# A change to a kernel

A Trainium2 kernel in raw Bass for eight cores. Each change is traced through the code before it is run; then its result is given, and at the end why.

## The inputs

From the reference program:

~~~python
D_MODEL = 1024
BATCH = 8
SEQ = 2048
DEPTH = 1
HEAD_DIM = 64
ATTN_HEADS = 8
DILATION_GROUPS = ((128, 1), (512, 4), (2048, 16))
N_GROUPS = len(DILATION_GROUPS)
ATTN_WIDTH = ATTN_HEADS * HEAD_DIM
QKV_WIDTH = N_GROUPS * ATTN_WIDTH
BLOCK = 128
ROPE_THETA = 10000.0
NEG_INF = -1e30
SSM_GROUP = 16
SSM_GROUPS = 32
SSM_WIDTH = SSM_GROUP * SSM_GROUPS
SSM_STATE = 64
DT_MIN = 1e-3
DT_MAX = 1e-1
N_BRANCH = 2
IN_WIDTH = 3 * QKV_WIDTH + SSM_WIDTH + N_BRANCH * D_MODEL
D_FF = -(-(8 * D_MODEL) // (3 * 256)) * 256
DN_ALPHA = (2.0 * DEPTH) ** 0.25
DN_BETA = (8.0 * DEPTH) ** -0.25
LN_EPS = 1e-5
def setup_inputs(seed: int = 0) -> dict:
    key = jax.random.key(seed)
    ks = jax.random.split(key, 24)
    f32 = jnp.float32
    L = DEPTH
    def nrm(k, shape, scale):
        return jax.random.normal(k, shape, f32) * scale
    x = jax.random.normal(ks[0], (BATCH, SEQ, D_MODEL), f32)
    w_in = nrm(ks[1], (L, D_MODEL, IN_WIDTH), D_MODEL ** -0.5)
    b_gate = nrm(ks[2], (L, N_BRANCH, D_MODEL), 0.02)
    w_attn_br = nrm(ks[3], (L, ATTN_WIDTH, D_MODEL), ATTN_WIDTH ** -0.5)
    w_ssm_br = nrm(ks[4], (L, SSM_WIDTH, D_MODEL), SSM_WIDTH ** -0.5)
    w_out = nrm(ks[5], (L, D_MODEL, D_MODEL), DN_BETA * D_MODEL ** -0.5)
    ssm_a_re = -0.5 + nrm(ks[6], (L, SSM_GROUPS, SSM_STATE), 0.01)
    ssm_a_im = (math.pi * jnp.arange(SSM_STATE, dtype=f32))[None, None, :] + nrm(ks[7], (L, SSM_GROUPS, SSM_STATE), 0.01)
    ssm_log_dt = jax.random.uniform(ks[8], (L, SSM_GROUPS), f32, math.log(DT_MIN), math.log(DT_MAX))
    ssm_b_re = nrm(ks[9], (L, SSM_GROUPS, SSM_STATE, SSM_GROUP), (2 * SSM_GROUP) ** -0.5)
    ssm_b_im = nrm(ks[10], (L, SSM_GROUPS, SSM_STATE, SSM_GROUP), (2 * SSM_GROUP) ** -0.5)
    ssm_c_re = nrm(ks[11], (L, SSM_GROUPS, SSM_GROUP, SSM_STATE), SSM_STATE ** -0.5)
    ssm_c_im = nrm(ks[12], (L, SSM_GROUPS, SSM_GROUP, SSM_STATE), SSM_STATE ** -0.5)
    ssm_d = nrm(ks[13], (L, SSM_WIDTH), 1.0)
    w_glu = nrm(ks[14], (L, SSM_WIDTH, 2 * SSM_WIDTH), SSM_WIDTH ** -0.5)
    ln1_g = 1.0 + nrm(ks[15], (L, D_MODEL), 0.02)
    ln1_b = nrm(ks[16], (L, D_MODEL), 0.02)
    w_ff_gate = nrm(ks[17], (L, D_MODEL, D_FF), D_MODEL ** -0.5)
    w_ff_up = nrm(ks[18], (L, D_MODEL, D_FF), D_MODEL ** -0.5)
    w_ff_down = nrm(ks[19], (L, D_FF, D_MODEL), DN_BETA * D_FF ** -0.5)
    ln2_g = 1.0 + nrm(ks[20], (L, D_MODEL), 0.02)
    ln2_b = nrm(ks[21], (L, D_MODEL), 0.02)
    return {"x": x, "w_in": w_in, "b_gate": b_gate, "w_attn_br": w_attn_br,
            "w_ssm_br": w_ssm_br, "w_out": w_out, "ssm_a_re": ssm_a_re,
            "ssm_a_im": ssm_a_im, "ssm_log_dt": ssm_log_dt, "ssm_b_re": ssm_b_re,
            "ssm_b_im": ssm_b_im, "ssm_c_re": ssm_c_re, "ssm_c_im": ssm_c_im,
            "ssm_d": ssm_d, "w_glu": w_glu, "ln1_g": ln1_g, "ln1_b": ln1_b,
            "w_ff_gate": w_ff_gate, "w_ff_up": w_ff_up, "w_ff_down": w_ff_down,
            "ln2_g": ln2_g, "ln2_b": ln2_b}
~~~

## The kernel

This version passes the check below. Parts that the changes do not touch are left out, as marked.

~~~python
import math
from contextlib import ExitStack
import numpy as np
import concourse.bass as bass
import concourse.mybir as mybir
from concourse.bass_utils import run_bass_kernel_spmd
F32 = mybir.dt.float32
BF16 = mybir.dt.bfloat16
I32 = mybir.dt.int32
AF = mybir.ActivationFunctionType
ALU = mybir.AluOpType
S_LEN = 2048
D = 1024
# ... lines 14 to 23 left out
def _consts():
    c = {}
    c["ident"] = np.eye(128, dtype=np.float32)
    half = 32
# ... lines 28 to 38 left out
def build_program():
    nc = bass.Bass("TRN2", target_bir_lowering=False)
    def din(name, shape, dt=F32):
        return nc.dram_tensor(name, list(shape), dt, kind="ExternalInput").ap()
# ... lines 43 to 59 left out
    w_fd_d = din("w_ff_down", [128, 22, D])
    out_d = nc.dram_tensor("out", [S_LEN, D], F32, kind="ExternalOutput").ap()
    hscr = nc.dram_tensor("hscr", [S_LEN, D], F32, kind="Internal").ap()
    mscr = nc.dram_tensor("mscr", [4, 128, 5, 2048], BF16, kind="Internal").ap()
    escr = nc.dram_tensor("escr", [4, 128, 2, 1024], F32, kind="Internal").ap()
    gtb = nc.dram_tensor("gtb", [8, 128, NKT, 2, 128], BF16, kind="Internal").ap()
    ffb = nc.dram_tensor("ffb", [11, 128, NKT, 2, 256], BF16, kind="Internal").ap()
    brb = nc.dram_tensor("brb", [128, 20, 1024], BF16, kind="Internal").ap()
    fdb = nc.dram_tensor("fdb", [128, 22, D], BF16, kind="Internal").ap()
    kscr = nc.dram_tensor("kscr", [32, 16, KROW], BF16, kind="Internal").ap()
    def at(name, word, shape, dt):
        return nc.alloc_sbuf_tensor_at(name, list(shape), dt, offset=SBUF0 + 4 * word)
    class Arena:
        def __init__(self, word):
            self.word = word
        def take(self, name, shape, dt):
            n = 1
            for v in shape[1:]:
                n *= v
            t = at(name, self.word, shape, dt)
            self.word += n // 2 if dt == BF16 else n
            assert SBUF0 + 4 * self.word <= 229368, name
            return t
    fixed = Arena(0)
    xT = fixed.take("xT", [128, NKT, S_LEN], BF16)
    ident = fixed.take("ident", [128, 128], BF16)
# ... lines 86 to 89 left out
    A0 = fixed.word
# ... lines 91 to 94 left out
    YgT = at("YgT", A0 + 4096, [128, 4, 4, 512], BF16)
    ar = Arena(A0 + 4096)
# ... lines 97 to 101 left out
    WB = [ar.take("WB%d" % i, [128, NKT, 768], BF16) for i in range(2)]
# ... lines 103 to 109 left out
    ECB = [at("ECB%d" % i, A0 + 2048 * i, [128, 2, 1024], F32) for i in range(2)]
    xin = [at("xin%d" % i, A0 + 37888 + 512 * i, [128, D], BF16) for i in range(8)]
# ... lines 112 to 114 left out
    W1B = [at("W1B%d" % i, A0 + 12288 + 1024 * i, [128, 2048], BF16) for i in range(2)]
    WDB = [at("WDB%d" % i, A0 + 14336 + 1024 * i, [128, 2048], BF16) for i in range(2)]
    GX = at("GX", A0 + 16384, [128, 2048], F32)
    GX2 = at("GX2", A0 + 29696, [128, 2048], F32)
    PEX, PTU, PKI = (at(nm, A0 + 16384 + 544 * i, [128, 32, 17], F32) for i, nm in enumerate(("PEX", "PTU", "PKI")))
# ... lines 120 to 125 left out
    ULB = [at("ULB%d" % i, A0 + 2048 + 512 * i, [128, 1024], BF16) for i in range(4)]
    KSB = at("KSB", A0 + 31744, [128, 4, 2, KROW], BF16)
    ar = Arena(A0 + 41984)
    X2 = ar.take("X2", [128, 32, 16], F32)
# ... lines 130 to 169 stand in the diff
    PSALL = es.enter_context(nc.psum_tensor("ps", [128, 8, 512], F32))
    PS = [PSALL[:, i, :] for i in range(8)]
    def sem(name):
        return es.enter_context(nc.semaphore(name))
    def sems(name, n):
        return [sem("%s%d" % (name, i)) for i in range(n)]
    d_ident, d_ssmc, d_rope = sem("d_ident"), sem("d_ssmc"), sem("d_rope")
    d_xin = sems("d_xin", 8)
    d_wqkv = sems("d_wqkv", 2)
    d_wu, d_wv0 = sem("d_wu"), sem("d_wv0")
# ... lines 180 to 187 stand in the diff
    d_xj, d_hs, d_out, d_hj = sems("d_xj", 2), sems("d_hs", 4), sems("d_out", 2), sems("d_hj", 2)
    p_xt, a_xev = sem("p_xt"), sem("a_xev")
    g_vones = sem("g_vones")
    p_proj, v_rmul, v_q, g_q = sem("p_proj"), sem("v_rmul"), sem("v_q"), sem("g_q")
    p_v, a_vev = sem("p_v"), sem("a_vev")
    p_qk, a_exp, g_sel, p_pv, v_acc = sem("p_qk"), sem("a_exp"), sem("g_sel"), sem("p_pv"), sem("v_acc")
    a_nln, a_nexp, v_norm = sem("a_nln"), sem("a_nexp"), sem("v_norm")
    v_gen, a_gen = sem("v_gen"), sem("a_gen")
    p_u, a_uev, p_ul, a_ul = sem("p_u"), sem("a_uev"), sem("p_ul"), sem("a_ul")
# ... lines 197 to 203 stand in the diff
    p_wo, v_res, v_st, a_sq, v_nb, a_ln, v_lg, g_lb = (sem("p_wo"), sem("v_res"), sem("v_st"), sem("a_sq"),
                                                       sem("v_nb"), sem("a_ln"), sem("v_lg"), sem("g_lb"))
    a_hb, p_ht, v_ht = sem("a_hb"), sem("p_ht"), sem("v_ht")
    p_ff, a_sg, v_at, p_dn = sem("p_ff"), sem("a_sg"), sem("v_at"), sem("p_dn")
# ... lines 208 to 214 left out
    for it in range(6):
        for blk in range(16):
            count += len(key_blocks(it, blk))
# ... lines 218 to 223 stand in the diff
    def chunks(t, n):
        return t.rearrange("p (k c) -> p k c", k=n)
    V = {}
    def dve_program(e):
# ... lines 228 to 234 left out
        for it in range(6):
            for bi in range(16):
# ... lines 237 to 243 left out
                if it == 3:
                    for m in NORM_MUL.get(bi, ()):
                        norm_mul(e, 0, m)
                if it == 0 and bi == 0:
# ... lines 248 to 255 stand in the diff
        c, half = divmod(u, 2)
        n = it * 8 + c
        qk, tc = divmod(c, 4)
        ps = PS[2 * (c % 2) + half if it == 0 else 6 + half]
        csl = slice(tc * 512, (tc + 1) * 512)
        cs, sn = cosT[:, csl], sinT[:, csl]
        e.wait_ge(p_proj, 2 * n + half + 1)
        if half == 0:
            if n:
                e.wait_ge(v_q, n)
            e.tensor_tensor(out=RA[:], in0=ps, in1=cs, op=ALU.mult).then_inc(v_rmul, 1)
            if n >= 2:
                e.wait_ge(g_q, n - 1)
            e.tensor_tensor(out=RC[n % 2][:], in0=ps, in1=sn, op=ALU.mult).then_inc(v_rmul, 1)
        else:
# ... lines 271 to 273 left out
            e.tensor_tensor(out=(Qg if qk == 0 else Kg)[it % 2][:, 0, csl], in0=RA[:], in1=RB[:],
# ... lines 275 to 295 left out
        if (it, bi) in PHASE_STEPS:
# ... lines 297 to 303 left out
    def norm_mul(e, hq, m):
        if hq == 0 and m == 0:
            for i in range(2):
                e.wait_ge(d_es[i], 32)
        tc, pr = divmod(m, 2)
        csl = slice(tc * 512, (tc + 1) * 512)
        e.wait_ge(a_nexp, 8 * hq + m + 1)
        for i in range(2):
            e.tensor_tensor(out=attnT[64 * i:64 * i + 64, tc, 2 * hq + pr, :], in0=ACC[0:64, 2 * pr + i, csl],
                            in1=ZT[0:64, i, :], op=ALU.mult).then_inc(v_norm, 1)
    k = [0]
    def mark(ins):
        k[0] += 1
        return ins.then_inc(v_gen, 1)
# ... lines 318 to 320 left out
    def tt(e, out, in0, in1, op):
        own(e)
        mark(e.tensor_tensor(out=out, in0=in0, in1=in1, op=op))
    def ts(e, out, in0, s1, op0):
        own(e)
        mark(e.tensor_scalar(out=out, in0=in0, scalar1=s1, scalar2=None, op0=op0))
    def cp(e, out, in_):
        own(e)
        mark(e.tensor_copy(out=out, in_=in_))
    def magnitude(e, out, in_):
        own(e)
        mark(e.scalar_tensor_tensor(out=out, in0=in_, scalar=-1.0, in1=in_, op0=ALU.mult, op1=ALU.max))
# ... lines 333 to 345 left out
    def dve_prepare(e):
# ... lines 347 to 371 left out
        mark(e.reciprocal(out=sc(iDEN), in_=sc(iDEN)))
# ... lines 373 to 410 left out
        for q in range(4):
# ... lines 412 to 423 left out
            V["xr", q] = k[0]
# ... lines 425 to 427 left out
    def phases(e, q, step):
        ec = ECB[q % 2]
        if step == 0:
            if q >= 2:
                e.wait_ge(d_es[q % 2], 16)
            tt(e, ec[:, 1, :].rearrange("p (g c) -> p g c", g=8),
               CIDX.rearrange("p (o c) -> p o c", o=1).to_broadcast([128, 8, 128]),
               over_cols(TH16[:, 8 * q:8 * q + 8], 128), ALU.mult)
        elif step == 1:
            cp(e, ec[:, 0, :].bitcast(I32), ec[:, 1, :])
        elif step == 2:
            cp(e, ec[:, 0, :], ec[:, 0, :].bitcast(I32))
        else:
# ... lines 441 to 491 stand in the diff
            j = 4 * c + i
            for nh in range(2):
                hsl = slice(nh * 512, (nh + 1) * 512)
# ... lines 495 to 500 left out
                e.scalar_tensor_tensor(out=HT1[i][:, hsl], in0=XJ[j % 2][:, hsl], scalar=ALPHA, in1=PS[6 + nh],
# ... lines 502 to 505 left out
            for nh in range(2):
                e.bn_stats(out=STC[:, i, 6 * nh:6 * nh + 6], in_=HT1[i][:, nh * 512:(nh + 1) * 512]).then_inc(v_st, 1)
# ... lines 508 to 609 left out
    def pe_program(e):
# ... lines 611 to 616 left out
        for it in range(6):
            for bi in range(16):
# ... lines 619 to 622 left out
                    projection(e, it + 1, todo[1:])
                else:
# ... lines 625 to 632 stand in the diff
        for u in us:
            if u < 16:
# ... lines 635 to 637 left out
    def qk_proj(e, it, u):
        c, half = divmod(u, 2)
# ... lines 640 to 643 left out
        if it == 0:
            bank = 2 * (c % 2) + half
            if c >= 2:
                e.wait_ge(v_rmul, 4 * (n - 2) + 2 + 2 * half)
        else:
            bank = 6 + half
# ... lines 650 to 703 left out
    def pe_prepare(e):
        def transpose_x(j):
# ... lines 706 to 708 left out
            pst = PS[6 + j % 2].bitcast(BF16)
# ... lines 710 to 712 left out
        def input_map(q):
            e.wait_ge(v_gen, V["ls", q])
            for hb in range(2):
                if q:
                    e.wait_ge(a_w1, 2 * (q - 1) + hb + 1)
                pst = PS[2 + hb].bitcast(BF16)
                for i in range(8):
                    g8, mh = divmod(8 * hb + i, 2)
# ... lines 721 to 733 left out
        def chunk_inputs(q):
            e.wait_ge(a_uev, 16)
            for hb in range(2):
                n = 2 * q + hb
                e.wait_ge(*((a_xev, 16) if n < 2 else (a_ul, n - 1)))
                pst = PS[6 + hb].bitcast(BF16)
                for i in range(8):
                    g8, mh = divmod(8 * hb + i, 2)
# ... lines 742 to 769 left out
        for q in range(3):
            chunk_inputs(q)
# ... lines 772 to 836 stand in the diff
                    if f >= 2:
                        e.wait_ge(v_ys if which == 0 else a_glu, n - 1)
                    elif tc:
                        e.wait_ge(v_ma if which == 0 else v_ms, tc * 8 - 1 + f)
                    col = (f + 4 * which) * 128
                    for kt in range(4):
                        ins = e.matmul(PS[2 * (f % 2) + which], lhsT=Wglu[:, kt, col:col + 128], rhs=YgT[:, tc, kt, :],
                                       start=(kt == 0), stop=(kt == 3))
                    ins.then_inc(p_glu, 1)
            for dt in range(8):
                n = tc * 8 + dt
                if n < 8:
                    e.wait_ge(d_wgf[n % NWG], 16 * (n // NWG + 1))
                else:
                    e.wait_ge(d_wg[n % NWG], 16 * (n // NWG - (1 if n % NWG < 2 else 0)))
                for br in range(2):
# ... lines 853 to 856 left out
                    for kt in range(NKT):
                        ins = e.matmul(PS[4 + br], lhsT=WG[n % NWG][:, kt, br, :], rhs=xT[:, kt, csl],
                                       start=(kt == 0), stop=(kt == NKT - 1))
                    ins.then_inc(p_gate, 1)
                if dt < 2:
                    e.wait_ge(v_ys, tc * 4 + 3 + dt)
# ... lines 863 to 869 stand in the diff
                ins.then_inc(p_ba, 1)
                e.wait_ge(*((v_ys, tc * 4 + 4) if dt < 2 else (v_ms, n - 1)))
                for kt in range(4):
                    ins = e.matmul(PS[1 + 2 * (n % 2)], lhsT=Wsb[:, kt, dt * 128:(dt + 1) * 128],
# ... lines 874 to 884 left out
    def mix_proj(e, c):
        if c == 0:
            e.wait_ge(d_wo, 16)
# ... lines 888 to 897 left out
    def h_transpose(e, c):
        for j in range(4 * c, 4 * c + 4):
# ... lines 900 to 904 left out
            pst = PS[4 + j % 2].bitcast(BF16)
# ... lines 906 to 944 left out
    def act_program(e):
        act_prepare(e)
        for it in range(6):
            for bi in range(16):
# ... lines 949 to 951 left out
                        if u >= 16:
                            values_out(e, it + 1, u - 16)
# ... lines 954 to 959 stand in the diff
                    e.wait_ge(v_gen, V["turn", q])
# ... lines 961 to 969 stand in the diff
        n = 16 * it + bi
        nk = len(key_blocks(it, bi))
        e.wait_ge(p_qk, n + 1)
        if n >= 2:
            e.wait_ge(p_pv, n - 1)
        e.activation(out=PB[bi % 2][:, :, 0:nk, :],
                     in_=PSALL[:, 0:4, 0:nk * 128].rearrange("p h (k q) -> p h k q", k=nk),
                     func=AF.Exp, scale=0.125).then_inc(a_exp, 1)
    def norm_exp(e, hq, m):
        tc, pr = divmod(m, 2)
        n = 8 * hq + m
        e.wait_ge(v_acc, 48 * (hq + 1))
        if n:
            e.wait_ge(a_nexp, n)
        e.activation(out=ZT[64:128, :, :], in_=ACC[64:128, 2 * pr:2 * pr + 2, tc * 512:(tc + 1) * 512],
                     func=AF.Ln).then_inc(a_nln, 1)
        e.wait_ge(a_nln, n + 1)
        if n:
            e.wait_ge(v_norm, 2 * n)
        e.activation(out=ZT[0:64, :, :], in_=ZT[64:128, :, :], func=AF.Exp, scale=-1.0).then_inc(a_nexp, 1)
# ... lines 990 to 994 left out
    def act_prepare(e):
# ... lines 996 to 1047 left out
        for s_ in range(16):
# ... lines 1049 to 1052 left out
            e.activation(out=U_sb[:, :, 15 - s_, :], in_=PS[s_ % 2].rearrange("p (g h) -> p g h", g=32),
                         func=AF.Copy).then_inc(a_uev, 1)
        for q in range(3):
            chunk_out(q)
# ... lines 1057 to 1074 stand in the diff
    def ln_norm(e, c, i):
        e.wait_ge(v_nb, 2 * c + 2)
        e.activation(out=HT1[i][:], in_=HT1[i][:], func=AF.Identity, scale=STC[:, i, 15:16],
                     bias=STC[:, i, 16:17]).then_inc(a_ln, 1)
    def ln_cast(e, c, i):
# ... lines 1080 to 1082 left out
        e.activation(out=HB[i][:], in_=HT1[i][:], func=AF.Copy).then_inc(a_hb, 1)
    def act_mix(e):
        for tc in range(4):
            for f in range(4):
# ... lines 1087 to 1090 left out
                elif tc:
                    e.wait_ge(g_mx, 8 * tc)
# ... lines 1093 to 1133 left out
    def pool_program(e):
# ... lines 1135 to 1139 left out
        def load_qkv(it):
# ... lines 1141 to 1143 left out
            if it >= 2:
                e.wait_ge(p_v, 8 * (it - 1))
# ... lines 1146 to 1149 left out
        def copies(it):
            if it == 0:
                e.wait_ge(d_ks, 16 * 16)
                for lo, src in ((0, w_glu_d), (4, w_ab_d), (8, w_sb_d)):
                    e.dma_start(out=brb[:, lo:lo + 4, :], in_=src).then_inc(d_cb, 16)
            if it == 1:
# ... lines 1156 to 1164 stand in the diff
        for j in range(4, 8):
            load_x(j)
# ... lines 1167 to 1180 left out
        for it in range(6):
            for bi in range(16):
                mask(e, it, bi)
                if it < 5:
                    for u in units(bi):
                        if u < 16 and u % 2:
                            rope_add(e, it + 1, u // 2)
# ... lines 1188 to 1194 stand in the diff
        n = it * 8 + c
        qk, tc = divmod(c, 4)
        e.wait_ge(v_rmul, 4 * n + 4)
        e.tensor_tensor(out=(Qg if qk == 0 else Kg)[it % 2][:, 1, tc * 512:(tc + 1) * 512], in0=RC[n % 2][:],
                        in1=RD[n % 2][:], op=ALU.add).then_inc(g_q, 1)
    def mask(e, it, bi):
        e.wait_ge(a_exp, 16 * it + bi + 1)
        for ki, kb in enumerate(key_blocks(it, bi)):
# ... lines 1203 to 1206 left out
    def load_x_rows(e, j):
        if j >= 2:
            e.wait_ge(v_res, 2 * (j - 1))
        e.dma_start(out=XJ[j % 2][:], in_=x_tiles[j]).then_inc(d_xj[j % 2], 16)
    def ln_shift(e, c, i):
        j = 4 * c + i
        e.wait_ge(v_lg, j + 1)
        e.tensor_tensor(out=HT1[i][:], in0=HT1[i][:], in1=LN1[:, 1, :], op=ALU.add).then_inc(g_lb, 1)
# ... lines 1215 to 1225 stand in the diff
            e.dma_start(out=WG[n % NWG][:], in_=w_gate_d[n]).then_inc(d_wgf[n % NWG], 16)
        for n in range(6):
            load_wg(n)
        for tc in range(4):
            for dt in range(8):
                n = tc * 8 + dt
                e.wait_ge(v_ms, n + 1)
                if tc >= 2 and dt == 0:
                    e.wait_ge(p_wo, 8 * (tc - 1))
                e.tensor_tensor(out=MX[tc % 2][:, dt, :], in0=TM[n % 2][0][:], in1=TM[n % 2][1][:],
                                op=ALU.add).then_inc(g_mx, 1)
# ... lines 1237 to 1252 left out
    def pool_ffn(e):
        for j in range(16):
            e.wait_ge(v_lg, 17 + j)
            e.tensor_tensor(out=PRE[j % 2][:], in0=PRE[j % 2][:], in1=LN2[:, 1, :], op=ALU.add).then_inc(g_lb, 1)
            e.wait_ge(g_lb, 17 + j)
            e.dma_start(out=o_tiles[j], in_=PRE[j % 2][:]).then_inc(d_out[j % 2], 16)
    def sp_program(e):
# ... lines 1260 to 1264 left out
        e.wait_ge(v_gen, V["ls", 1])
        e.dma_start(out=cosT[:], in_=cos_d).then_inc(d_rope, 16)
# ... lines 1267 to 1280 stand in the diff
        store_chunk(1)
        store_chunk(2)
        store_maps(3)
        store_chunk(3)
        for q in range(4):
            e.wait_ge(v_gen, V["tap", q])
# ... lines 1287 to 1290 left out
        for q in range(4):
            wi = mscr[q, :, 3:5, :].rearrange("p a (g m c) -> p (a g) m c", g=4, m=2)
            for mh in range(2):
                for s_ in range(8):
                    o = (8 * mh + s_) * 16
                    e.dma_start(out=wi[16 * s_:16 * s_ + 16, :, mh, :],
                                in_=kscr[8 * q:8 * q + 8, :, o:o + 256].rearrange("g h c -> h g c")).then_inc(d_kx, 16)
        for q in range(4):
            e.wait_ge(a_ec, 2 * q + 2)
            e.dma_start(out=escr[q], in_=ECB[q % 2][:]).then_inc(d_es[q % 2], 16)
        for i in range(2):
            e.wait_ge(d_w1s[i], 32)
            e.wait_ge(d_wds[i], 32)
            e.wait_ge(d_es[i], 32)
# ... lines 1305 to 1326 stand in the diff
            e.wait_ge(d_wgf[n % NWG], 16 * (n // NWG + 1))
            e.dma_start(out=gtb[n], in_=WG[n % NWG][:]).then_inc(d_gs[n % NWG], 16)
        def load_wg(n):
            e.wait_ge(p_gate, 2 * (n - NWG) + 2)
            if n < 16:
                e.wait_ge(d_gs[(n - 8) % NWG], 16 * ((n - 8) // NWG + 1))
                if n < 14:
                    e.wait_ge(d_gs[n % NWG], 16 * ((n - NWG) // NWG + 1))
            e.dma_start(out=WG[n % NWG][:], in_=gtb[n % 8]).then_inc(d_wg[n % NWG], 16)
# ... lines 1336 to 1339 left out
        def load_h_rows(j):
            e.wait_ge(v_res, 32 + 2 * (j - 1) if j >= 2 else 32)
            e.wait_ge(d_hs[j % 4], 16 * (j // 4 + 1))
            e.dma_start(out=XJ[j % 2][:], in_=hscr[j * 128:(j + 1) * 128, :]).then_inc(d_hj[j % 2], 16)
# ... lines 1344 to 1349 stand in the diff
        store_wg(6)
        store_wg(7)
        for n in range(8, 32):
            load_wg(n)
            if n == 24:
                e.wait_ge(d_cf, 176)
                e.wait_ge(p_ba, 16)
                load_wf(0)
                load_wf(1)
        e.wait_ge(p_glu, 32)
        load_wf(2)
        load_wf(3)
        e.wait_ge(p_ba, 32)
        load_wf(4)
        load_wf(5)
        e.wait_ge(p_gate, 64)
        load_wf(6)
        e.wait_ge(d_cd, 32)
        e.wait_ge(p_bs, 32)
        e.wait_ge(v_ms, 32)
        e.wait_ge(g_mx, 32)
        e.dma_start(out=Wdn[:, 0:14, :], in_=fdb[:, 0:14, :]).then_inc(d_wdn, 16)
        loaded = 7
        for qt in range(4):
# ... lines 1374 to 1376 left out
            for kk in range(qt * 11, qt * 11 + 11):
# ... lines 1378 to 1380 left out
                if kk == 4:
                    e.wait_ge(p_wo, 32)
                    e.dma_start(out=Wdn[:, 14:22, :], in_=fdb[:, 14:22, :]).then_inc(d_wdn, 16)
# ... lines 1384 to 1440 left out
    for it in range(6):
# ... lines 1442 to 1468 left out
~~~

## The check

Each version is built for the chip and then run in the instruction-level simulator with its race detector on. The run must end, and the outputs must be finite and agree with the reference within bounds. A version can fail by a data race, a semaphore race, a deadlock, NaN or inf, wrong values, a read of memory that it has not written, or a refusal by the build. The simulator fills memory that was never written with NaN and refuses most reads of bytes that still belong to an earlier tile.

## Change 1, to the kernel above

~~~diff
--- before.py
+++ after.py
@@ -130,40 +130,41 @@
     Y1 = ar.take("Y1", [128, 32, 16], F32)
     Y2 = ar.take("Y2", [128, 32, 16], F32)
     PR = ar.take("PR", [128, 32, 17], F32)
-    MQ = [at("MQ%d" % i, A0 + o, [128, 5, 2048], BF16) for i, o in enumerate((16384, 23552))]
-    WI = [MQ[i][:, 3:5, :].rearrange("p a (g m c) -> p (a g) m c", g=4, m=2) for i in range(2)]
-    EQ = [at("EQ%d" % i, A0 + o, [128, 2, 1024], F32) for i, o in enumerate((21504, 33792))]
-    Ytok = at("Ytok", A0 + 28672, [128, 16, 128], BF16)
-    ar = Arena(A0 + 29696)
-    BM1 = ar.take("BM1", [128, 1024], F32)
-    BM2 = ar.take("BM2", [128, 1024], F32)
-    BSW = ar.take("BSW", [128, 1024], F32)
-    BGS = ar.take("BGS", [128, 1024], F32)
-    HP = at("HP", A0 + 35840, [128, 8, 128], BF16)
+    EQ = [at("EQ%d" % i, A0 + o, [128, 2, 1024], F32) for i, o in enumerate((19456, 33792))]
+    SCA = [at("SCA%d" % i, A0 + o, [128, 2, 2048], BF16) for i, o in enumerate((21504, 35840))]
+    SCB = [at("SCB%d" % i, A0 + o, [128, 3, 2048], BF16) for i, o in enumerate((23552, 26624))]
+    WI = [SCB[i][:, 1:3, :].rearrange("p a (g m c) -> p (a g) m c", g=4, m=2) for i in range(2)]
+    ar = Arena(A0 + 16384)
+    BM1 = ar.take("BM1", [128, 512], F32)
+    BM2 = ar.take("BM2", [128, 512], F32)
+    BGS = ar.take("BGS", [128, 512], F32)
+    HP = ar.take("HP", [128, 8, 128], BF16)
+    Ytok = ar.take("Ytok", [128, 16, 128], BF16)
     YS = [at("YS%d" % i, A0 + 16384 + 1024 * i, [128, 4, 512], BF16) for i in range(2)]
-    Wglu = at("Wglu", A0 + 12288, [128, 4, 1024], BF16)
-    Wab = at("Wab", A0 + 14336, [128, 4, 1024], BF16)
-    Wsb = at("Wsb", A0 + 36352, [128, 4, 1024], BF16)
+    Wglu = at("Wglu", A0 + 29696, [128, 4, 1024], BF16)
+    Wab = at("Wab", A0 + 31744, [128, 4, 1024], BF16)
+    Wsb = at("Wsb", A0 + 38400, [128, 4, 1024], BF16)
     Wo = at("Wo", A0 + 40448, [128, 8, 1024], BF16)
     MX = [at("MX%d" % i, A0 + o, [128, 8, 512], BF16) for i, o in enumerate((18432, 22016))]
     WG = [at("WG%d" % i, A0 + o, [128, NKT, 2, 128], BF16)
-          for i, o in enumerate((9216, 10240, 11264, 38400, 39424, 20480))]
+          for i, o in enumerate((20480, 9216, 10240, 11264, 36352, 37376))]
     NWG = 6
     GT = [[at("GT%d%d" % (i, b), A0 + 35328 + 512 * i + 256 * b, [128, 512], BF16) for b in range(2)] for i in range(2)]
-    TM = [[at("TM%d%d" % (i, b), A0 + 33280 + 1024 * i + 512 * b, [128, 512], F32) for b in range(2)] for i in range(2)]
+    TM = [[at("TM%d%d" % (i, b), A0 + (33792 + 1024 * i + 512 * b - 512 if i + b else 29184), [128, 512], F32)
+           for b in range(2)] for i in range(2)]
     LN1 = at("LN1", A0 + 24064, [128, 2, D], F32)
-    HT1 = [at("HT1%d" % i, A0 + 26112 + 1024 * i, [128, D], F32) for i in range(4)]
-    XJ = [at("XJ%d" % i, A0 + 30208 + 1024 * i, [128, D], F32) for i in range(2)]
-    HB = [at("HB%d" % i, A0 + o, [128, D], BF16) for i, o in enumerate((32256, 32768, 8192, 8704))]
+    HT1 = [at("HT1%d" % i, A0 + 12288 + 1024 * i, [128, D], F32) for i in range(4)]
+    XJ = [at("XJ%d" % i, A0 + 26112 + 1024 * i, [128, D], F32) for i in range(2)]
+    HB = [at("HB%d" % i, A0 + o, [128, D], BF16) for i, o in enumerate((28160, 28672, 8192, 8704))]
     DDG = at("DDG", A0 + 44544, [128, 4, 2, 16], F32)
     STC = at("STC", A0 + 44544, [128, 4, 17], F32)
     LN2 = at("LN2", A0 + 24064, [128, 2, D], F32)
     Wdn = at("Wdn", A0 + 33280, [128, 22, D], BF16)
     WF = [at("WF%d" % i, A0 + o, [128, NKT, 2, 256], BF16)
-          for i, o in enumerate((0, 4096, 12288, 6144, 2048, 14336, 10240))]
+          for i, o in enumerate((0, 4096, 29696, 6144, 2048, 31744, 10240))]
     NWS = 7
     AT = at("AT", A0 + 16384, [128, 22, 512], BF16)
-    PRE = [at("PRE%d" % i, A0 + 26112 + 1024 * i, [128, D], F32) for i in range(2)]
+    PRE = [at("PRE%d" % i, A0 + 12288 + 1024 * i, [128, D], F32) for i in range(2)]
     SG = at("SG", A0 + 9216, [128, 512], F32)
     ST = [at("ST%d" % i, A0 + 44616 + 32 * i, [128, 32], F32) for i in range(2)]
     es = ExitStack()
@@ -180,8 +181,8 @@
     d_prm, d_bc, d_ddg = sem("d_prm"), sem("d_bc"), sem("d_ddg")
     d_w1s, d_wds, d_uls, d_ks, d_es = sems("d_w1s", 2), sems("d_wds", 2), sems("d_uls", 4), sem("d_ks"), sems("d_es", 2)
     d_kx = sem("d_kx")
-    d_mq, d_eq = sems("d_mq", 2), sems("d_eq", 2)
-    d_wbr, d_wg, d_wo = sem("d_wbr"), sems("d_wg", NWG), sem("d_wo")
+    d_ma, d_mb, d_eq = sems("d_ma", 2), sems("d_mb", 2), sems("d_eq", 2)
+    d_wgl, d_wbr, d_wg, d_wo = sem("d_wgl"), sem("d_wbr"), sems("d_wg", NWG), sem("d_wo")
     d_wgf, d_gs = sems("d_wgf", NWG), sems("d_gs", NWG)
     d_cf, d_cd, d_cb = sem("d_cf"), sem("d_cd"), sem("d_cb")
     d_ln1, d_ln2, d_wdn, d_wf = sem("d_ln1"), sem("d_ln2"), sem("d_wdn"), sems("d_wf", NWS)
@@ -197,7 +198,8 @@
     g_zero, p_w1, a_w1, p_km, a_km, a_wd = (sem("g_zero"), sem("p_w1"), sem("a_w1"),
                                                     sem("p_km"), sem("a_km"), sem("a_wd"))
     a_ec, g_hp0 = sem("a_ec"), sem("g_hp0")
-    p_bu, a_sw, p_y, a_gel, p_yt = sem("p_bu"), sem("a_sw"), sem("p_y"), sem("a_gel"), sem("p_yt")
+    p_bu, a_sw, p_y, a_gel, p_yt, a_yg = (sem("p_bu"), sem("a_sw"), sem("p_y"), sem("a_gel"), sem("p_yt"),
+                                           sem("a_yg"))
     p_glu, a_glu, v_ys = sem("p_glu"), sem("a_glu"), sem("v_ys")
     p_gate, a_gate, p_ba, p_bs, v_ma, v_ms, g_mx = (sem("p_gate"), sem("a_gate"), sem("p_ba"), sem("p_bs"),
                                                     sem("v_ma"), sem("v_ms"), sem("g_mx"))
@@ -218,6 +220,11 @@
             n_masks[it, blk] = count
     def units(bi):
         return range(3 * bi // 2, 3 * (bi + 1) // 2)
+    SCAN_STEPS = {1: ("s", 0), 2: ("s", 1), 3: ("y", 0), 4: ("s", 2), 5: ("y", 1), 6: ("t", 0), 7: ("s", 3),
+                  8: ("y", 2), 9: ("s", 4), 10: ("y", 3), 11: ("t", 1), 12: ("s", 5), 13: ("y", 4), 14: ("s", 6),
+                  15: ("y", 5)}
+    def scan_step(it, bi):
+        return SCAN_STEPS.get(bi, ("", 0)) if it == 5 else ("", 0)
     def block_cols(t, d, bi):
         r, b = divmod(bi, S_LEN // (128 * d))
         return t[:, b * 128 * d:(b + 1) * 128 * d].rearrange("p (a r) -> p a r", r=d)[:, :, r]
@@ -248,8 +255,14 @@
                     for i in range(2):
                         e.wait_ge(d_w1s[i], 32)
                         e.wait_ge(d_wds[i], 32)
+                kind, h = scan_step(it, bi - 1)
+                if kind == "s":
+                    states_out(e, h)
+                kind, h = scan_step(it, bi)
+                if kind == "s":
+                    states_scan(e, h)
                 accumulate(e, it, bi)
-        dve_scan(e)
+        dve_scan_end(e)
         dve_mix(e)
         dve_ffn(e)
     def rope(e, it, u):
@@ -441,51 +454,46 @@
             tt(e, ec[:, 1, :], ec[:, 1, :], ec[:, 0, :], ALU.subtract)
             magnitude(e, ec[:, 0, :], ec[:, 1, :])
             V["turn", q] = k[0]
-    def states_scan(e, q):
-        ec, es2 = EQ[q % 2][:, 0, :], EQ[q % 2][:, 1, :]
-        e.wait_ge(d_eq[q % 2], 16 * (q // 2 + 1))
-        e.wait_ge(p_bu, q + 1)
-        tt(e, BM1[:], PSALL[:, 0:2, :].rearrange("p b c -> p (b c)"), ec, ALU.mult)
-        tt(e, BM2[:], PSALL[:, 2:4, :].rearrange("p b c -> p (b c)"), es2, ALU.mult)
-        V["bm", q] = k[0]
+    def phase_tiles(h):
+        q, csl = h // 2, slice(512 * (h % 2), 512 * (h % 2) + 512)
+        return EQ[q % 2][:, 0, csl], EQ[q % 2][:, 1, csl]
+    def states_scan(e, h):
+        ec, es2 = phase_tiles(h)
+        e.wait_ge(d_eq[h // 2 % 2], 16 * (h // 4 + 1))
+        e.wait_ge(p_bu, h + 1)
+        if h == 0:
+            e.wait_ge(g_q, 48)
+        tt(e, BM1[:], PS[6], ec, ALU.mult)
+        tt(e, BM2[:], PS[7], es2, ALU.mult)
+        V["bm", h] = k[0]
         tt(e, BM1[:], BM1[:], BM2[:], ALU.add)
-        if q:
-            e.wait_ge(a_sw, 2 * q)
-        for g8 in range(8):
-            gg = 8 * q + g8
-            if g8 == 0:
+        for i in range(4):
+            gg = 4 * h + i
+            if i == 0:
                 own(e)
-            mark(e.tensor_tensor_scan(out=BGS[:, g8 * 128:(g8 + 1) * 128],
+            mark(e.tensor_tensor_scan(out=BGS[:, i * 128:(i + 1) * 128],
                                       data0=RHO16[:, gg:gg + 1].to_broadcast([128, 128]),
-                                      data1=BM1[:, g8 * 128:(g8 + 1) * 128], initial=0.0,
+                                      data1=BM1[:, i * 128:(i + 1) * 128], initial=0.0,
                                       op0=ALU.mult, op1=ALU.add))
-        V["scan", q] = k[0]
-    def states_out(e, q):
-        ec, es2 = EQ[q % 2][:, 0, :], EQ[q % 2][:, 1, :]
+        V["scan", h] = k[0]
+    def states_out(e, h):
+        ec, es2 = phase_tiles(h)
         tt(e, BM1[:], BGS[:], ec, ALU.mult)
-        e.wait_ge(a_sw, 2 * (q + 1))
-        tt(e, BM2[:], BSW[:], es2, ALU.mult)
-        if q:
-            e.wait_ge(p_y, 4 * q)
-        tt(e, HP[:, :, 1:128], BM1[:].rearrange("p (g c) -> p g c", g=8)[:, :, 0:127],
-           BM2[:].rearrange("p (g c) -> p g c", g=8)[:, :, 0:127], ALU.subtract)
-        V["hp", q] = k[0]
-    def y_out(e, q):
-        for hb in range(2):
-            e.wait_ge(p_yt, 2 * q + hb + 1)
-            cp(e, YgT[:, :, q, :].rearrange("p a (c t) -> p a c t", t=16)[:, :, :, 8 * hb:8 * hb + 8],
-               PS[6 + hb].bitcast(BF16).rearrange("p (t a c) -> p a c t", t=8, a=4))
-        V["yg", q] = k[0]
-    def dve_scan(e):
-        states_scan(e, 0)
-        for m in range(8):
+        e.wait_ge(a_sw, 2 * (h + 1))
+        tt(e, BM2[:], BM2[:], es2, ALU.mult)
+        if h >= 2:
+            e.wait_ge(p_y, 2 * (h - 1))
+        tt(e, HP[:, 4 * (h % 2):4 * (h % 2) + 4, 1:128], BM1[:].rearrange("p (g c) -> p g c", g=4)[:, :, 0:127],
+           BM2[:].rearrange("p (g c) -> p g c", g=4)[:, :, 0:127], ALU.subtract)
+        V["hp", h] = k[0]
+    def dve_scan_end(e):
+        norm_mul(e, 1, 0)
+        states_scan(e, 7)
+        for m in range(1, 3):
             norm_mul(e, 1, m)
-        states_out(e, 0)
-        for q in range(1, 4):
-            states_scan(e, q)
-            states_out(e, q)
-            y_out(e, q - 1)
-        y_out(e, 3)
+        states_out(e, 7)
+        for m in range(3, 8):
+            norm_mul(e, 1, m)
     MEAN, VAR, ROOT, RSTD, SHIFT = (STC[:, :, 12 + i] for i in range(5))
     def ln_stats(e, c):
         for i in range(4):
@@ -625,8 +633,19 @@
                     projection(e, it + 1, todo[1:])
                     if it < 5:
                         scores(e, it + 1, 0)
+                kind, n = scan_step(it, bi)
+                if kind == "s":
+                    chunk_states(e, n)
+                elif kind == "y":
+                    chunk_outputs(e, n)
+                elif kind == "t":
+                    turn_outputs(e, n)
                 values(e, it, bi)
-        pe_scan(e)
+        turn_outputs(e, 2)
+        chunk_states(e, 7)
+        chunk_outputs(e, 6)
+        chunk_outputs(e, 7)
+        turn_outputs(e, 3)
         pe_mix(e)
         pe_ffn(e)
     def projection(e, it, us):
@@ -772,65 +791,67 @@
         input_map(3)
         taps(3)
         chunk_inputs(3)
-    def pe_scan(e):
-        def chunk_states(q):
-            mq = MQ[q % 2]
-            e.wait_ge(d_mq[q % 2], 16 * (q // 2 + 1))
-            if q:
-                e.wait_ge(v_gen, V["bm", q - 1])
-            else:
-                e.wait_ge(a_exp, 96)
-            for g8 in range(8):
-                w = mq[:, 0, g8 * 256:(g8 + 1) * 256]
-                u = mq[:, 2, g8 * 256:(g8 + 1) * 256]
-                csl = slice((g8 % 4) * 128, (g8 % 4) * 128 + 128)
+    def chunk_states(e, h):
+        sca = SCA[h // 2 % 2]
+        if h % 2 == 0:
+            e.wait_ge(d_ma[h // 2 % 2], 32 * (h // 4 + 1))
+        if h == 0:
+            e.wait_ge(a_vev, 48)
+        elif h == 1:
+            e.wait_ge(v_gen, V["bm", 0])
+        elif h % 2 == 0 or h < 3:
+            e.wait_ge(a_gel, 2 * (h - 1))
+        else:
+            e.wait_ge(a_yg, h - 1)
+        for i in range(4):
+            g8 = 4 * (h % 2) + i
+            w = sca[:, 1, g8 * 256:(g8 + 1) * 256]
+            u = sca[:, 0, g8 * 256:(g8 + 1) * 256]
+            csl = slice(i * 128, i * 128 + 128)
+            for mh in range(2):
+                ins = e.matmul(PS[6][:, csl], lhsT=w[:, mh * 128:(mh + 1) * 128],
+                               rhs=u[:, mh * 128:(mh + 1) * 128], start=(mh == 0), stop=(mh == 1))
+            for half in range(2):
                 for mh in range(2):
-                    ins = e.matmul(PS[g8 // 4][:, csl], lhsT=w[:, mh * 128:(mh + 1) * 128],
-                                   rhs=u[:, mh * 128:(mh + 1) * 128], start=(mh == 0), stop=(mh == 1))
-                for half in range(2):
-                    for mh in range(2):
-                        ins = e.matmul(PS[2 + g8 // 4][64 * half:64 * half + 64, csl],
-                                       lhsT=w[:, mh * 128 + 64 * (1 - half):mh * 128 + 64 * (1 - half) + 64],
-                                       rhs=u[:, mh * 128:(mh + 1) * 128], start=(mh == 0), stop=(mh == 1),
-                                       tile_position=(0, 64 * half))
-            ins.then_inc(p_bu, 1)
-        chunk_states(0)
-        for q in range(4):
-            if q < 3:
-                chunk_states(q + 1)
-            mq = MQ[q % 2]
-            e.wait_ge(v_gen, V["hp", q])
-            if q == 0:
-                e.wait_ge(g_hp0, 1)
-            for gp in range(4):
-                if 4 * q + gp >= 2:
-                    e.wait_ge(a_gel, 4 * q + gp - 1)
-                else:
-                    e.wait_ge(v_acc, 96)
-                for i in range(2):
-                    g8 = gp * 2 + i
-                    osl = PS[4 + gp % 2][:, i * 256:(i + 1) * 256]
-                    u = mq[:, 2, g8 * 256:(g8 + 1) * 256]
-                    e.matmul(osl, lhsT=u[:, 0:128], rhs=WI[q % 2][:, g8, 0, :], start=True, stop=False)
-                    e.matmul(osl, lhsT=u[:, 128:256], rhs=WI[q % 2][:, g8, 1, :], start=False, stop=False)
-                    ins = e.matmul(osl, lhsT=HP[:, g8, :], rhs=mq[:, 1, g8 * 256:(g8 + 1) * 256], start=False, stop=True)
-                ins.then_inc(p_y, 1)
-            e.wait_ge(a_gel, 4 * (q + 1))
-            if q:
-                e.wait_ge(v_gen, V["yg", q - 1])
-            else:
-                e.wait_ge(a_vev, 48)
-            for hb in range(2):
-                pst = PS[6 + hb].bitcast(BF16)
-                for i in range(8):
-                    ins = e.transpose(pst[:, i * 128:(i + 1) * 128], Ytok[:, hb * 8 + i, :], ident[:])
-                ins.then_inc(p_yt, 1)
+                    ins = e.matmul(PS[7][64 * half:64 * half + 64, csl],
+                                   lhsT=w[:, mh * 128 + 64 * (1 - half):mh * 128 + 64 * (1 - half) + 64],
+                                   rhs=u[:, mh * 128:(mh + 1) * 128], start=(mh == 0), stop=(mh == 1),
+                                   tile_position=(0, 64 * half))
+        ins.then_inc(p_bu, 1)
+    def chunk_outputs(e, h):
+        q = h // 2
+        sca, scb = SCA[q % 2], SCB[q % 2]
+        if h % 2 == 0:
+            e.wait_ge(d_mb[q % 2], 16 * (q // 2 + 1))
+        e.wait_ge(v_gen, V["hp", h])
+        if h == 0:
+            e.wait_ge(g_hp0, 1)
+        if h < 7:
+            e.wait_ge(v_gen, V["bm", h + 1])
+        else:
+            e.wait_ge(a_gel, 14)
+        for gp in range(2):
+            for i in range(2):
+                g8 = 4 * (h % 2) + gp * 2 + i
+                osl = PS[6 + gp][:, i * 256:(i + 1) * 256]
+                u = sca[:, 0, g8 * 256:(g8 + 1) * 256]
+                e.matmul(osl, lhsT=u[:, 0:128], rhs=WI[q % 2][:, g8, 0, :], start=True, stop=False)
+                e.matmul(osl, lhsT=u[:, 128:256], rhs=WI[q % 2][:, g8, 1, :], start=False, stop=False)
+                ins = e.matmul(osl, lhsT=HP[:, g8, :], rhs=scb[:, 0, g8 * 256:(g8 + 1) * 256], start=False, stop=True)
+            ins.then_inc(p_y, 1)
+    def turn_outputs(e, q):
+        e.wait_ge(a_gel, 4 * (q + 1))
+        for hb in range(2):
+            pst = PS[6 + hb].bitcast(BF16)
+            for i in range(8):
+                ins = e.transpose(pst[:, i * 128:(i + 1) * 128], Ytok[:, hb * 8 + i, :], ident[:])
+            ins.then_inc(p_yt, 1)
     def pe_mix(e):
         def mixing(tc):
             csl = slice(tc * 512, (tc + 1) * 512)
             if tc == 0:
-                e.wait_ge(d_wbr, 16)
-                e.wait_ge(v_gen, V["yg", 3])
+                e.wait_ge(d_wgl, 16)
+                e.wait_ge(a_yg, 8)
             for f in range(4):
                 n = tc * 4 + f
                 for which in range(2):
@@ -863,7 +884,7 @@
                 else:
                     e.wait_ge(v_ma, n - 1)
                 if n == 0:
-                    e.wait_ge(d_wbr, 48)
+                    e.wait_ge(d_wbr, 32)
                 for kt in range(4):
                     ins = e.matmul(PS[2 * (n % 2)], lhsT=Wab[:, kt, dt * 128:(dt + 1) * 128], rhs=attnT[:, tc, kt, :],
                                    start=(kt == 0), stop=(kt == 3))
@@ -954,6 +975,13 @@
                 if it == 3:
                     for m in NORM_LN.get(bi, ()):
                         norm_exp(e, 0, m)
+                kind, h = scan_step(it, bi - 1)
+                if kind == "s":
+                    swap(e, h)
+                elif kind == "y":
+                    gelu(e, h)
+                elif kind == "t":
+                    y_out(e, h)
                 if (it, bi) in PHASE_SINES:
                     q = PHASE_SINES[it, bi]
                     ec = ECB[q % 2]
@@ -961,9 +989,17 @@
                     e.activation(out=ec[:, 1, :], in_=ec[:, 1, :], func=AF.Sin, scale=SGN).then_inc(a_ec, 1)
                     e.activation(out=ec[:, 0, :], in_=ec[:, 0, :], func=AF.Sin, scale=-TWO_PI,
                                  bias=math.pi / 2).then_inc(a_ec, 1)
-        for m in range(8):
+        gelu(e, 5)
+        norm_exp(e, 1, 0)
+        y_out(e, 2)
+        norm_exp(e, 1, 1)
+        swap(e, 7)
+        gelu(e, 6)
+        norm_exp(e, 1, 2)
+        gelu(e, 7)
+        y_out(e, 3)
+        for m in range(3, 8):
             norm_exp(e, 1, m)
-        act_scan(e)
         act_mix(e)
         act_ffn(e)
     def exponential(e, it, bi):
@@ -1057,18 +1093,27 @@
         input_map_out(3)
         taps_out(3)
         chunk_out(3)
-    def act_scan(e):
-        for q in range(4):
-            e.wait_ge(v_gen, V["scan", q])
-            e.activation(out=BSW[0:64, :], in_=BGS[64:128, :], func=AF.Copy).then_inc(a_sw, 1)
-            e.activation(out=BSW[64:128, :], in_=BGS[0:64, :], func=AF.Copy).then_inc(a_sw, 1)
-            for gp in range(4):
-                e.wait_ge(p_y, 4 * q + gp + 1)
-                if q and gp == 0:
-                    e.wait_ge(p_yt, 2 * q)
-                e.activation(out=Ytok[:].rearrange("p t (g h) -> p g t h", g=8)[:, gp * 2:gp * 2 + 2, :, :],
-                             in_=PS[4 + gp % 2].rearrange("p (k t h) -> p k t h", k=2, t=16),
-                             func=AF.Gelu_apprx_tanh).then_inc(a_gel, 1)
+    def swap(e, h):
+        e.wait_ge(v_gen, V["scan", h])
+        e.activation(out=BM2[0:64, :], in_=BGS[64:128, :], func=AF.Copy).then_inc(a_sw, 1)
+        e.activation(out=BM2[64:128, :], in_=BGS[0:64, :], func=AF.Copy).then_inc(a_sw, 1)
+    def gelu(e, h):
+        for gp in range(2):
+            e.wait_ge(p_y, 2 * h + gp + 1)
+            if h >= 2 and h % 2 == 0 and gp == 0:
+                e.wait_ge(p_yt, h)
+            g8 = 4 * (h % 2) + 2 * gp
+            e.activation(out=Ytok[:].rearrange("p t (g h) -> p g t h", g=8)[:, g8:g8 + 2, :, :],
+                         in_=PS[6 + gp].rearrange("p (k t h) -> p k t h", k=2, t=16),
+                         func=AF.Gelu_apprx_tanh).then_inc(a_gel, 1)
+    def y_out(e, q):
+        if q == 0:
+            e.wait_ge(v_q, 48)
+        for hb in range(2):
+            e.wait_ge(p_yt, 2 * q + hb + 1)
+            e.activation(out=YgT[:, :, q, :].rearrange("p a (c t) -> p a c t", t=16)[:, :, :, 8 * hb:8 * hb + 8],
+                         in_=PS[6 + hb].bitcast(BF16).rearrange("p (t a c) -> p a c t", t=8, a=4),
+                         func=AF.Copy).then_inc(a_yg, 1)
     def ln_root(e, c):
         e.wait_ge(v_st, 13 * c + 13)
         e.activation(out=ROOT, in_=ROOT, func=AF.Sqrt).then_inc(a_sq, 1)
@@ -1156,9 +1201,9 @@
                 e.dma_start(out=brb[:, 12:20, :], in_=w_out_d).then_inc(d_cb, 16)
             for kk in {1: (0, 1), 2: (2, 3, 4, 5), 3: (6, 7, 8, 9), 4: (10,)}.get(it, ()):
                 e.dma_start(out=ffb[kk], in_=w_ff_d[kk]).then_inc(d_cf, 16)
-            if it >= 4:
-                fsl = slice(11 * (it - 4), 11 * (it - 3))
-                e.dma_start(out=fdb[:, fsl, :], in_=w_fd_d[:, fsl, :]).then_inc(d_cd, 16)
+            if it == 4:
+                e.dma_start(out=fdb[:, 0:11, :], in_=w_fd_d[:, 0:11, :]).then_inc(d_cd, 16)
+                e.dma_start(out=fdb[:, 11:22, :], in_=w_fd_d[:, 11:22, :]).then_inc(d_cd, 16)
         for j in range(4):
             load_x(j)
         e.dma_start(out=WB[0][:, :, 512:768], in_=w_qkv_d[0][:, :, 512:768]).then_inc(d_wv0, 16)
@@ -1188,7 +1233,11 @@
                 if bi == 0:
                     if it < 4:
                         load_qkv(it + 2)
-                    copies(it)
+                    if it < 5:
+                        copies(it)
+                    else:
+                        e.wait_ge(g_q, 48)
+                        e.memset(HP[:, :, 0:1], 0.0).then_inc(g_hp0, 1)
         pool_mix(e)
         pool_ffn(e)
     def rope_add(e, it, c):
@@ -1215,11 +1264,13 @@
         e.wait_ge(g_lb, j + 1)
         e.dma_start(out=hscr[j * 128:(j + 1) * 128, :], in_=HT1[i][:]).then_inc(d_hs[i], 16)
     def pool_mix(e):
-        e.wait_ge(v_norm, 32)
-        e.memset(HP[:, :, 0:1], 0.0).then_inc(g_hp0, 1)
         def load_wg(n):
-            if n == 5:
+            if n == 0:
                 e.wait_ge(p_y, 12)
+            if n == 1:
+                e.wait_ge(v_norm, 32)
+            if n == 4:
+                e.wait_ge(p_y, 16)
             if n >= NWG:
                 e.wait_ge(p_gate, 2 * (n - NWG) + 2)
                 e.wait_ge(d_gs[n % NWG], 16)
@@ -1267,14 +1318,14 @@
         e.dma_start(out=sinT[:], in_=sin_d).then_inc(d_rope, 16)
         def store_maps(q):
             e.wait_ge(a_w1, 2 * q + 2)
-            e.dma_start(out=mscr[q, :, 0, :], in_=W1B[q % 2][:]).then_inc(d_w1s[q % 2], 16)
+            e.dma_start(out=mscr[q, :, 1, :], in_=W1B[q % 2][:]).then_inc(d_w1s[q % 2], 16)
             e.wait_ge(a_wd, q + 1)
-            e.dma_start(out=mscr[q, :, 1, :], in_=WDB[q % 2][:]).then_inc(d_wds[q % 2], 16)
+            e.dma_start(out=mscr[q, :, 2, :], in_=WDB[q % 2][:]).then_inc(d_wds[q % 2], 16)
         def store_chunk(q):
             for hb in range(2):
                 n = 2 * q + hb
                 e.wait_ge(a_ul, n + 1)
-                e.dma_start(out=mscr[q, :, 2, hb * 1024:(hb + 1) * 1024], in_=ULB[n % 4][:]).then_inc(d_uls[n % 4], 16)
+                e.dma_start(out=mscr[q, :, 0, hb * 1024:(hb + 1) * 1024], in_=ULB[n % 4][:]).then_inc(d_uls[n % 4], 16)
         for q in range(3):
             store_maps(q)
         store_chunk(0)
@@ -1305,22 +1356,31 @@
         for i in range(4):
             e.wait_ge(d_uls[i], 32)
         e.wait_ge(d_kx, 64 * 16)
-        for q in range(4):
-            if q == 0:
-                e.wait_ge(v_q, 48)
-                e.wait_ge(g_q, 48)
-                e.wait_ge(p_v, 48)
-            elif q == 1:
-                e.wait_ge(p_pv, 80)
-            else:
+        def load_phases(q):
+            e.dma_start(out=EQ[q % 2][:], in_=escr[q]).then_inc(d_eq[q % 2], 16)
+            e.dma_start(out=SCA[q % 2][:, 0, :], in_=mscr[q, :, 0, :]).then_inc(d_ma[q % 2], 16)
+        def load_input_map(q):
+            e.dma_start(out=SCA[q % 2][:, 1, :], in_=mscr[q, :, 1, :]).then_inc(d_ma[q % 2], 16)
+        def load_kernels(q):
+            e.dma_start(out=SCB[q % 2][:], in_=mscr[q, :, 2:5, :]).then_inc(d_mb[q % 2], 16)
+        e.wait_ge(p_v, 40)
+        load_phases(0)
+        e.wait_ge(p_v, 48)
+        load_input_map(0)
+        e.wait_ge(p_qk, 80)
+        load_kernels(0)
+        e.wait_ge(p_pv, 80)
+        for q in range(1, 4):
+            if q >= 2:
                 e.wait_ge(p_y, 4 * (q - 1))
-            e.dma_start(out=MQ[q % 2][:], in_=mscr[q]).then_inc(d_mq[q % 2], 16)
-            e.dma_start(out=EQ[q % 2][:], in_=escr[q]).then_inc(d_eq[q % 2], 16)
-            if q == 2:
-                e.wait_ge(v_norm, 32)
-                e.wait_ge(d_cb, 64)
-                e.dma_start(out=Wglu[:], in_=brb[:, 0:4, :]).then_inc(d_wbr, 16)
+            load_phases(q)
+            load_input_map(q)
+            load_kernels(q)
+        e.wait_ge(p_qk, 96)
+        e.wait_ge(d_cb, 64)
+        e.dma_start(out=Wglu[:], in_=brb[:, 0:4, :]).then_inc(d_wgl, 16)
         e.dma_start(out=Wab[:], in_=brb[:, 4:8, :]).then_inc(d_wbr, 16)
+        e.wait_ge(p_pv, 96)
         e.dma_start(out=Wsb[:], in_=brb[:, 8:12, :]).then_inc(d_wbr, 16)
         lnt_v = lnt_d.rearrange("p (k d) -> p k d", k=4)
         def store_wg(n):
@@ -1344,6 +1404,7 @@
         for n in range(6):
             store_wg(n)
             if n == 2:
+                e.wait_ge(v_norm, 32)
                 e.dma_start(out=Wo[:], in_=brb[:, 12:20, :]).then_inc(d_wo, 16)
         e.wait_ge(p_y, 16)
         e.dma_start(out=LN1[:], in_=lnt_v[:, 0:2, :]).then_inc(d_ln1, 16)
~~~

### Trace

1. Hunks, in the diff's order:
 - Layout: `EQ`, `SCA`, `SCB`, `BM1`, `BM2`, `BGS`, `HP`, `Ytok`, `Wglu`, `Wab`, `Wsb`, `WG`, `TM`, `HT1`, `XJ`, `HB`, `PRE` and `WF` slots 2 and 5 move; `Wdn`, `AT` and `Wo` stay.
 - Semaphores: `d_mq` becomes `d_ma`/`d_mb`; `d_wgl` and `a_yg` are new.
 - `SCAN_STEPS` puts half-scans h=0..6 into iteration 5.
 - DVE: `states_scan`/`states_out` by half on PS[6], PS[7]; `dve_scan_end`.
 - PE: `chunk_states`, `chunk_outputs`, `turn_outputs` on banks 6 and 7; `d_wbr` 48 becomes 32.
 - ACT: `swap`, `gelu`, `y_out`.
 - Pool: `fdb` copies both at it 4, `HP` memset at it 5, new `load_wg` waits.
 - SP: `mscr` rows permuted, loads split, `v_norm` wait moved before `Wo`.

2. PSUM banks 6 and 7 on PE, in order s0 s1 y0 s2 y1 t0 s3 y2 s4 y3 t1 s5 y4 s6 y5 t2 s7 y6 y7 t3. s1 waits `V["bm", 0]`; y0 waits `bm` 1; s2 waits `a_gel` 2, which is y0's two; y1 waits `bm` 2; t0 waits `a_gel` 4; s3 waits `a_yg` 2, the two of `y_out(0)`. Middle: s4 waits `a_gel` 6 (y0, y1, y2), s5 waits `a_yg` 4, s6 waits `a_gel` 10. End: s7 waits `a_yg` 6, y7 `a_gel` 14, t3 `a_gel` 16. Each reuse follows the last reader of the bank.

3. Did dropping `e.wait_ge(v_acc, 96)` expose banks 4 and 5 to the gate matmuls? PE waits `a_yg` 8, whose ACT instructions follow `norm_exp(1, 0)`, and that waits `v_acc` 48*2 = 96. Ordered.

4. Deadlock? y0 (PE bi=3) needs `hp` 0 from DVE bi=2, which needs `a_sw` 2 from ACT bi=2, which needs `scan` 0 from DVE bi=1 and p_bu 1 from PE bi=1. s3 (PE bi=7) needs `y_out(0)` from ACT bi=7, fed by t0 at PE bi=6. Tail: ACT `gelu(5)`, `norm_exp(1,0)`, `y_out(2)` release s7; DVE has `norm_mul(1,0)` then `states_scan(7)`; ACT `norm_exp(1,1)` needs `v_norm` 18, given; `swap(7)`, `gelu(6)`, `norm_exp(1,2)` needs 20, given by `norm_mul(1,1)`; `states_out(7)` then releases y7. No cycle in the printed lines.

5. Scan scratch. `BM2` is read by the add, then overwritten by `swap` after `V["scan", h]`; `states_out` waits `a_sw` 2(h+1), so `BGS` is free for the next scan. `HP` half h%2 waits `p_y` 2(h-1), the end of y(h-2). `Ytok` waits `p_yt` h for even h. The scan's operands keep one PSUM input each, which the Trainium skill's PSUM page requires of a VectorE instruction.

6. Loads. `SCA[0]` gets two DMAs per q, 32, and s0 waits 32, s4 waits 64. Reload of q=2 waits `p_y` 4, after y1, the last reader of q=0; q=3 waits 8. `mscr` row 0 is now u, row 1 W1, row 2 WD, rows 3:5 the taps; `sca[:, 0]`, `sca[:, 1]`, `scb[:, 0]` and `WI` from rows 1:3 of `SCB` agree. `d_cd` still reaches 32, `d_cb` 64. What occupies these words during attention is in lines left out.

7. Word ranges relative to A0. `BM1` 16384, `BM2` 16896, `BGS` 17408, `HP` 17920, `Ytok` 18432 to 19456. `EQ0` to 21504, `SCA0` to 23552, `SCB0` to 26624, `SCB1` to 29696, `Wglu` to 31744, `Wab` 31744 to 33792, `EQ1` to 35840, `SCA1` to 37888, `Wsb` 38400 to 40448, `Wo` from 40448. These do not overlap each other.

8. Mixing phase. `TM[0][0]` 29184 to 29696, the others 33792 to 35328; `HB[0]` and `HB[1]` 28160 to 29184; `XJ` 26112 to 28160; `HT1` 12288 to 16384. `WG0` at 20480 waits `p_y` 12 (`EQ0` is last read for q=2); `WG4`, `WG5` wait 16; `WG1` to `WG3` wait `v_norm` 32. `TM[0][0]` left 33280, where `Wab`'s tail now is. Does anything else start at 33280?

9. `Wdn = at("Wdn", A0 + 33280, [128, 22, D])` does. It holds 22 × 512 words, 33280 to 44544; row 0 is 33280 to 33792. `WF[5]` is now at 31744, shape [128, NKT, 2, 256]. With D = 1024 and 128-row tiles NKT is 8, so 4096 bf16 elements, 2048 words, 31744 to 33792. The other offsets 0, 2048, 4096, 6144 fit that spacing. `WF[5]` and `Wdn[:, 0, :]` therefore share 512 words on every partition. Before, `WF[5]` was 14336 to 16384 and met nothing of `Wdn`.

10. Is there an order between the two? SP runs `e.wait_ge(p_ba, 32)`, `load_wf(4)`, `load_wf(5)`, `e.wait_ge(p_gate, 64)`, `load_wf(6)`, then waits `d_cd` 32, `p_bs` 32, `v_ms` 32, `g_mx` 32 and issues `e.dma_start(out=Wdn[:, 0:14, :], in_=fdb[:, 0:14, :])`. None of those waits is on slot 5's `d_wf`. The awaited counts come from the mixing phase, which does not consume `WF[5]`. The body of `load_wf` is left out, but its DMA must fill `WF[5]` for kk=5, and nothing between it and the `Wdn` issue waits for its completion. The Trainium skill's DMA page says two DMAs through one engine or queue are not ordered in their writes; only the completion semaphore orders them. So two DMA writes to the same bytes are unordered.

11. Beyond that: row 0 of `Wdn` is needed through all four `qt`, while kk=12, 19 and so on refill slot 5, so the down weights or the gate/up weights would also be corrupted. That is a fault too, but met after the write-write race.

12. Remaining places. `WF[2]` at 29696 loads after `p_glu` 32, so `Wglu` is free. `WF[6]`, 10240 to 12288, follows `p_gate` 64, covering `WG2` and `WG3`. `AT`, 16384 to 22016, clears `PRE` at 12288. `SG` at 9216 lies in `WG1`, done by `p_gate` 64.

13. Weighing: the scan interleave holds together. The moved `WF[5]` overlaps `Wdn` by 512 words, with two DMA writes in flight and no wait between. It is structural on every schedule, and the race detector should report it before any output can be compared. Forecast: a data race, with wrong values as the second possibility.

Verdict before the run: it fails with a data race (chance of passing: 4 in 100).

### Result

The version failed with a data race.

~~~text
RaceCondition: Single-core race (core 0)
WRITE(Wdn_155) without proper synchronization with prior op WRITE(WF5_161) that updates d_wf5 to 16, but this WRITE only waited on d_wf5 >= 0. Both are SDMA packets (numbered per (queue, engine) ring, over the whole run, in the order their producers registered them): prior is packets on HWDGE queue of SP (qSPDynamicHW) engines 0,1,2,3,4,5,6,7,8,9,10,11,12,13,14,15 (#165 on engine 0); current is packets on HWDGE queue of SP (qSPDynamicHW) engines 0,1,2,3,4,5,6,7,8,9,10,11,12,13,14,15 (#167 on engine 0): same ring (engine 0), but no packet from #165 up to (not including) #167 carries DMB or WB,  [cut]
Prior Instruction I-13200 :  SP DMACopy out=[dt.bfloat16@WF5_161_set:[[4096, 128], [1, 4096]]] in=[dt.bfloat16@ffb_set+2621440:[[4096, 128], [1, 4096]]] queue=qSPDynamicHW mode=Copy oob_is_err=True cce_op=AluOpType.bypass single_packet=False ant_dge_precooked=True  update:S[d_wf5]+=16
Current Instruction I-13207 :  SP DMACopy out=[dt.bfloat16@Wdn_155_set:[[22528, 128], [1, 14336]]] in=[dt.bfloat16@fdb_set:[[22528, 128], [1, 14336]]] queue=qSPDynamicHW mode=Copy oob_is_err=True cce_op=AluOpType.bypass single_packet=False ant_dge_precooked=True  update:S[d_wdn]+=16
~~~

## Trying a fix

Steps 9 and 10 found this. The uncut operands match: prior WRITE(WF5_161) is I-13200 with `d_wf5`, current WRITE(Wdn_155) is I-13207, which waited only for `d_wf5 >= 0`. The repair needs disjoint words: 29184 to 33280 holds exactly `WF[2]` and `WF[5]` once `TM[0][0]` is dead.

~~~diff
--- before.py
+++ after.py
@@ -162,5 +162,5 @@
     Wdn = at("Wdn", A0 + 33280, [128, 22, D], BF16)
     WF = [at("WF%d" % i, A0 + o, [128, NKT, 2, 256], BF16)
-          for i, o in enumerate((0, 4096, 29696, 6144, 2048, 31744, 10240))]
+          for i, o in enumerate((0, 4096, 29184, 6144, 2048, 31232, 10240))]
     NWS = 7
     AT = at("AT", A0 + 16384, [128, 22, 512], BF16)
@@ -1419,4 +1419,5 @@
                 load_wf(1)
         e.wait_ge(p_glu, 32)
+        e.wait_ge(g_mx, 31)
         load_wf(2)
         load_wf(3)
~~~

`WF[2]` ends at 31232 and `WF[5]` at 33280, where `Wdn` starts, so refills stay clear too. `WF[2]` now covers `TM[0][0]`, last read at n=30; `g_mx` 31 orders that. `p_glu` 32 and `p_ba` 32 free `Wglu` and `Wab`. No mixing step consumes `WF`, so the wait closes no cycle. The remaining risk is a fault hidden in the large move of buffers or the tail of the scan. Chance of passing: 82 in 100.

The patched version passed the check.

The run confirms that the moved slots and the `g_mx` wait pass together, not each alone; the patched version was not run on a chip. The patch cures the fault. The new wait is there for `load_wf(2)` alone: `load_wf(3)` to `load_wf(5)` touch no word of `TM[0][0]`, but SP issues them behind it all the same.

## Why change 1 failed

Deciding rule, from the Trainium skill's DMA page: two DMAs on one queue are not ordered in their writes, and the order a kernel author has is a wait on the completion semaphore. Before the change slot 5 lay at 14336 to 16384, so `Wdn` needed no such wait. A chip would be harmed: even in order, one load overwrites the other's live weights. Not run on a chip.

The trace in hindsight. Steps 9 and 10 decided it. One sentence of step 10 is false in part: "The awaited counts come from the mixing phase" does not hold for `d_cd`, which counts Pool's two `fdb` copies issued in iteration 4; that count does not consume `WF[5]` either, so the conclusion stands. Step 10 inferred the body of `load_wf`; the message confirms its target, source block 5 (2621440 = 5 × 524288) and semaphore. Step 2's "Each reuse follows the last reader" starts at s1; s0's wait `a_vev` 48 was not traced and its earlier readers stand in left-out lines. Step 6 left the attention-time tenants open. The patched version keeps the scan code, its waits and those addresses, so the simulator found no fault there. Step 11's overwriting of live weights was not run as a separate failure; the patched version lacks it, as no `WF` slot extends past 33280.

To carry over. When an SBUF layout is repacked by hand-written offsets, add each moved buffer's size to its start and compare it with the buffers that stayed. Where two overlap, ask whether both are live together, and look for a wait that puts the later write after the last access to the earlier buffer. Where that access is a DMA's write, a wait on its completion semaphore, or on a count whose producer waited for it, gives that order.
